# A change to a kernel

A Trainium2 kernel in Tile. Each change is traced through the code before it is run; then its result is given, and at the end why.

## The inputs

From the reference program:

~~~python
D_MODEL = 1024
BATCH = 1
SEQ = 1024
DEPTH = 1
D_SSM = 1024
D_ATTN = 1024
D_MIX = D_SSM + D_ATTN
SSM_HEAD_DIM = 64
SSM_HEADS = D_SSM // SSM_HEAD_DIM
SSM_GROUPS = 2
SSM_HPG = SSM_HEADS // SSM_GROUPS
D_STATE = 128
D_CONV = 5
CHUNK = 128
CONV_CH = D_SSM + 2 * SSM_GROUPS * D_STATE
ATTN_HEAD_DIM = 64
ATTN_HEADS = D_ATTN // ATTN_HEAD_DIM
KV_HEADS = 4
Q_PER_KV = ATTN_HEADS // KV_HEADS
WINDOW = 128
BLK = 128
NUM_BUCKETS = 32
MAX_DISTANCE = 128
MAX_EXACT = 8
EPS = 1e-6
NEG_INF = -1e30
PROJ_SIZES = [
    D_SSM,
    CONV_CH,
    2 * SSM_HEADS,
    ATTN_HEADS * ATTN_HEAD_DIM,
    KV_HEADS * ATTN_HEAD_DIM,
    KV_HEADS * ATTN_HEAD_DIM,
    D_ATTN,
]
D_PROJ = int(sum(PROJ_SIZES))
PROJ_SPLITS = [int(s) for s in np.cumsum(PROJ_SIZES)[:-1]]
kernel_name = "hymba_ssd_swa_bidir_layer"
_drawn_inputs = setup_inputs
def setup_inputs(seed: int = 0) -> dict:
    key = jax.random.key(seed)
    ks = jax.random.split(key, 16)
    f32 = jnp.float32
    x = jax.random.normal(ks[0], (BATCH, SEQ, D_MODEL), f32)
    norm_in_g = 1.0 + 0.02 * jax.random.normal(ks[1], (D_MODEL,), f32)
    w_in = jax.random.normal(ks[2], (D_MODEL, D_PROJ), f32) * D_MODEL ** -0.5
    conv_w = jax.random.normal(ks[3], (D_CONV, CONV_CH), f32) * D_CONV ** -0.5
    conv_b = 0.02 * jax.random.normal(ks[4], (CONV_CH,), f32)
    dt0 = jnp.exp(jax.random.uniform(ks[5], (2, SSM_HEADS), f32,
                                     math.log(1e-3), math.log(1e-1)))
    dt_bias = dt0 + jnp.log(-jnp.expm1(-dt0))
    a_log = jnp.log(jax.random.uniform(ks[6], (2, SSM_HEADS), f32, 1.0, 16.0))
    d_skip = 1.0 + 0.1 * jax.random.normal(ks[7], (SSM_HEADS,), f32)
    ssd_norm_g = 1.0 + 0.02 * jax.random.normal(ks[8], (D_SSM,), f32)
    rel_bias = 0.1 * jax.random.normal(ks[9], (NUM_BUCKETS, ATTN_HEADS), f32)
    sink = 0.5 * jax.random.normal(ks[10], (ATTN_HEADS,), f32)
    attn_norm_g = 1.0 + 0.02 * jax.random.normal(ks[11], (D_ATTN,), f32)
    w_out = jax.random.normal(ks[12], (DEPTH, D_MIX, D_MODEL), f32) * D_MIX ** -0.5
    final_norm_g = 1.0 + 0.02 * jax.random.normal(ks[13], (D_MODEL,), f32)
    return {"x": x, "norm_in_g": norm_in_g, "w_in": w_in, "conv_w": conv_w,
            "conv_b": conv_b, "dt_bias": dt_bias, "a_log": a_log, "d_skip": d_skip,
            "ssd_norm_g": ssd_norm_g, "rel_bias": rel_bias, "sink": sink,
            "attn_norm_g": attn_norm_g, "w_out": w_out, "final_norm_g": final_norm_g}
def setup_inputs(seed=0):
    import zlib
    import numpy as np
    out = dict(_drawn_inputs(seed))
    spreads = {}
    factors = {'conv_b': 3.514,
     'ssd_norm_g': 6.181,
     'sink': 8.0,
     'attn_norm_g': 5.653,
     'final_norm_g': 2.738}
    for name, (base, spread) in spreads.items():
        noise = np.random.default_rng([zlib.crc32(name.encode()), seed]).standard_normal(out[name].shape)
        drawn = base * np.exp(spread * noise) if base else spread * noise
        out[name] = __import__('jax').numpy.asarray(drawn.astype(out[name].dtype))
    for name, factor in factors.items():
        out[name] = (out[name] * factor).astype(out[name].dtype)
    return out
~~~

## The kernel

This version passes the check below.

~~~python
from contextlib import ExitStack
import numpy as np
import concourse.bass as bass
import concourse.tile as tile
from concourse import bass_utils, mybir
from concourse.masks import make_identity
from concourse._compat import with_exitstack
F32 = mybir.dt.float32
F32R = mybir.dt.float32r
AF = mybir.ActivationFunctionType
ALU = mybir.AluOpType
PSUM = bass.MemoryType.PSUM
P = 128
S = 1024
D = 1024
NSB = S // P
NKB = D // P
H2 = S // 2
NG = 2
HPG = 8
NH = 16
NKV = 4
EPS = 1e-6
NEG = -1e30
XBC0, Z0, Q0, K0, GA0 = 0, 12, 20, 28, 30
NBLK = 38
@with_exitstack
def kernel_body(
    ctx: ExitStack,
    tc: tile.TileContext,
    x: bass.AP,
    w_blk: bass.AP,
    w_vdt: bass.AP,
    w_out: bass.AP,
    prm: bass.AP,
    dt_bias: bass.AP,
    a_log: bass.AP,
    d_skip: bass.AP,
    sink: bass.AP,
    rel_bias: bass.AP,
    fin_g: bass.AP,
    c_tri: bass.AP,
    c_hot: bass.AP,
    out: bass.AP,
    dbg=None,
):
    nc = tc.nc
    V, A, G, T = nc.vector, nc.scalar, nc.gpsimd, nc.tensor
    def scratch(name, shape, dt):
        if dbg is not None and name in dbg:
            return dbg[name]
        return tc.dram_tile(shape, dt, name=name)
    cs_d = scratch("cs_d", [2, P, P], F32)
    vec_d = scratch("vec_d", [NH, 512], F32)
    rep_d = scratch("rep_d", [NH, P, 512], F32)
    z_d = scratch("z_d", [8, P, S], F32)
    ga_d = scratch("ga_d", [8, P, S], F32)
    q_d = scratch("q_d", [2, NKV, 64, 16, 4, 64], F32)
    k_d = scratch("k_d", [2, NKV, 64, S], F32)
    v_d = scratch("v_d", [NKV, NSB, P, P], F32)
    yb_d = scratch("yb_d", [NG, NSB, P, 512], F32)
    y_d = scratch("y_d", [2, NSB, P, NG, 512], F32)
    rd_d = scratch("rd_d", [NKV, 2, 16, P], F32)
    o_d = scratch("o_d", [2, NSB, P, 8, P], F32)
    def pool(stack, name, bufs=1, **kw):
        return stack.enter_context(
            tc.tile_pool(name=name, bufs=bufs, reuse_waits="tile", **kw))
    const = pool(ctx, "const", side="left")
    psum = pool(ctx, "psum", space=PSUM)
    def bank(tag):
        return psum.tile([P, 512], F32, tag=tag, name=tag,
                         bufs={"mm": 3, "t": 2, "s": 2, "y": 1}[tag])
    prm_sb = const.tile([P, 96], F32, name="prm_sb")
    nc.sync.dma_start(out=prm_sb, in_=prm)
    g_in = prm_sb[:, 0:8]
    ssd_g = prm_sb[:, 80:88]
    att_g = prm_sb[:, 88:96]
    ident = const.tile([P, P], F32, name="ident")
    make_identity(nc, ident)
    nhalf = const.tile([P, 16], F32, name="nhalf")
    G.memset(nhalf, -0.5)
    ones = const.tile([P, P], F32, name="ones")
    G.memset(ones, 1.0)
    cw = prm_sb[:, 8:80]
    V.tensor_scalar(out=cw, in0=cw, scalar1=0.5, scalar2=None, op0=ALU.mult)
    dt = const.tile([P, 2, NSB, NH], F32, name="dt")
    cst = const.tile([P, 2, NSB, NH], F32, name="cst")
    ecs = const.tile([P, 2, NSB, NH], F32, name="ecs")
    wst = const.tile([P, 2, NSB, NH], F32, name="wst")
    dec = const.tile([P, 2, NSB, NH], F32, name="dec")
    ssq = const.tile([P, NG, NSB], F32, name="ssq")
    snk = const.tile([P, NH // 2], F32, name="snk")
    for a in range(2):
        r = sink[a:a + 1]
        nc.sync.dma_start(out=snk[a * 64:(a + 1) * 64],
                          in_=bass.AP(tensor=r.tensor, offset=r.offset, ap=[[0, 64], [2, NH // 2]]))
    nsnk = const.tile([P, NH // 2], F32, name="nsnk")
    V.tensor_scalar(out=nsnk, in0=snk, scalar1=-1.0, scalar2=None, op0=ALU.mult)
    def rsqrt(dst, src, scale, eps):
        n = src.shape[1]
        V.tensor_scalar(out=dst, in0=src, scalar1=scale, scalar2=eps, op0=ALU.mult, op1=ALU.add)
        G.tensor_tensor(out=dst, in0=dst, in1=nhalf[:, 0:n], op=ALU.pow)
    pa = ctx.enter_context(ExitStack())
    hp = pool(pa, "hp", side="left")
    wp = pool(pa, "wp", bufs=2, side="left")
    hhi = [hp.tile([P, NKB, H2], F32R, name=f"hhi{i}") for i in range(2)]
    hlo = [hp.tile([P, NKB, H2], F32R, name=f"hlo{i}") for i in range(2)]
    nsplit = [0]
    def load_split(src, shape, wpool, tag="w", eng=None):
        raw = wpool.tile(shape, F32, tag=tag + "raw", name=tag + "raw")
        nc.sync.dma_start(out=raw, in_=src)
        hi = wpool.tile(shape, F32R, tag=tag + "hi", name=tag + "hi")
        lo = wpool.tile(shape, F32R, tag=tag + "lo", name=tag + "lo")
        A.activation(out=hi, in_=raw, func=AF.Copy)
        nsplit[0] += 1
        eng = eng or (G if nsplit[0] % 3 == 0 else V)
        eng.tensor_tensor(out=lo, in0=raw, in1=hi.bitcast(F32), op=ALU.subtract)
        return hi, lo
    def proj_half(ws, sh):
        hi, lo = ws
        ps = bank("mm")
        n = 0
        for kb in range(NKB):
            for l, r in ((hi, hhi), (hi, hlo), (lo, hhi)):
                T.matmul(ps, lhsT=l[:, kb, :], rhs=r[sh][:, kb, :],
                         start=(n == 0), stop=(n == 3 * NKB - 1))
                n += 1
        return ps
    def proj_T(blk):
        if blk in early:
            yield from enumerate(early.pop(blk))
        else:
            ws = load_split(w_blk[blk], [P, NKB, P], wp)
            for sh in range(2):
                yield sh, proj_half(ws, sh)
    ev = pool(pa, "ev", bufs=2, side="left")
    cpc = ctx.enter_context(ExitStack())
    cp = pool(cpc, "cp", bufs=2, side="left")
    ssd = ctx.enter_context(ExitStack())
    gp = pool(ssd, "gp", side="right")
    def group_tiles():
        return (gp.tile([P, S], F32, tag="BT", name="BT"), gp.tile([P, S], F32, tag="CT", name="CT"),
                gp.tile([P, NSB, P], F32, tag="Bk", name="Bk"), gp.tile([P, NSB, 512], F32, tag="xk", name="xk"))
    tiles = group_tiles()
    s1c = ExitStack()
    s1 = pool(s1c, "s1", side="right")
    pre, early = {}, {}
    xts = [cp.tile([P, S + 4], F32, tag="pad", name="xt0")[:, 0:D]]
    xts += [tiles[3][:, 2 * i:2 * i + 2, :].rearrange("p b e -> p (b e)") for i in range(4)]
    xts += [tiles[2].rearrange("p b e -> p (b e)"), tiles[1], tiles[0]]
    for sb, xt in enumerate(xts):
        nc.sync.dma_start(out=xt, in_=x[sb * P:(sb + 1) * P, :])
        if sb == 3:
            pre[XBC0 + 8] = load_split(w_blk[XBC0 + 8], [P, NKB, P], wp, eng=G)
        if sb == 5:
            pre[XBC0 + 10] = load_split(w_blk[XBC0 + 10], [P, NKB, P], wp, eng=G)
    whi, wlo = load_split(w_vdt, [P, NKB, 288], s1, tag="wv", eng=G)
    for sh in range(2):
        banks = [bank(t) for t in (("mm", "mm", "mm", "t", "t", "s", "s", "y") if sh == 0 else "tstsytst")]
        for j, xt in enumerate(xts[4 * sh:4 * sh + 4]):
            junk = cp.tile([P, D], F32, tag="acc", name="junk")
            ss = s1.tile([P, 1], F32, tag="ss", name="ss", bufs=8)
            A.activation(out=junk, in_=xt, func=AF.Square, accum_out=ss)
            rs = s1.tile([P, 1], F32, tag="rs", name="rs", bufs=8)
            rsqrt(rs, ss, 1.0 / D, EPS)
            V.tensor_scalar(out=xt, in0=xt, scalar1=rs, scalar2=None, op0=ALU.mult)
            if sh == 0:
                for kb in range(NKB):
                    T.transpose(banks[kb][:, j * P:(j + 1) * P], xt[:, kb * P:(kb + 1) * P], ident)
        for kb in range(NKB):
            ps = banks[kb]
            if sh == 1:
                for j in range(4):
                    T.transpose(ps[:, j * P:(j + 1) * P], xts[4 * sh + j][:, kb * P:(kb + 1) * P], ident)
            A.activation(out=hhi[sh][:, kb, :], in_=ps, func=AF.Copy, scale=g_in[:, kb:kb + 1])
            V.scalar_tensor_tensor(out=hlo[sh][:, kb, :], in0=ps, scalar=g_in[:, kb:kb + 1],
                                   in1=hhi[sh][:, kb, :].bitcast(F32),
                                   op0=ALU.mult, op1=ALU.subtract)
        for blk, ws in pre.items():
            early.setdefault(blk, []).append(proj_half(ws, sh))
    dsb = gp.tile([P, NH], F32, name="dsb")
    nc.sync.dma_start(out=dsb, in_=bass.AP(tensor=d_skip.tensor, offset=d_skip.offset, ap=[[0, P], [1, NH]]))
    msk = gp.tile([P, 2, P], F32, name="msk")
    nc.sync.dma_start(out=msk, in_=c_tri)
    def conv(blk, dst):
        pad = cp.tile([P, S + 4], F32, tag="pad", name="pad")
        G.memset(pad[:, 0:2], 0.0)
        G.memset(pad[:, S + 2:S + 4], 0.0)
        for sh, ps in proj_T(XBC0 + blk):
            A.activation(out=pad[:, 2 + sh * H2:2 + (sh + 1) * H2], in_=ps, func=AF.Copy)
        acc = cp.tile([P, S], F32, tag="acc", name="acc")
        A.activation(out=acc, in_=pad[:, 0:S], func=AF.Identity,
                     scale=cw[:, blk * 6:blk * 6 + 1], bias=cw[:, blk * 6 + 5:blk * 6 + 6])
        for k in range(1, 5):
            V.scalar_tensor_tensor(out=acc, in0=pad[:, k:k + S], scalar=cw[:, blk * 6 + k:blk * 6 + k + 1],
                                   in1=acc, op0=ALU.mult, op1=ALU.add)
        th = pad[:, 0:S]
        A.activation(out=th, in_=acc, func=AF.Tanh)
        V.scalar_tensor_tensor(out=dst, in0=th, scalar=1.0, in1=acc, op0=ALU.add, op1=ALU.mult)
    def to_tokens(src, dst):
        for sh in range(2):
            ps = bank("t")
            for j in range(4):
                c = sh * 4 + j
                T.transpose(ps[:, j * P:(j + 1) * P], src[:, c * P:(c + 1) * P], ident)
            A.activation(out=dst[:, sh * 4:(sh + 1) * 4, :],
                         in_=ps.rearrange("p (c e) -> p c e", c=4), func=AF.Copy)
    def conv_bc(g, BT, CT, Bk):
        conv(8 + g, BT)
        to_tokens(BT, Bk)
        conv(10 + g, CT)
    conv_bc(0, *tiles[:3])
    with s1c:
        dtb = s1.tile([P, 32], F32, name="dtb")
        nc.sync.dma_start(out=dtb, in_=bass.AP(tensor=dt_bias.tensor, offset=dt_bias.offset, ap=[[0, P], [1, 32]]))
        Ab = s1.tile([P, 32], F32, name="Ab")
        nc.sync.dma_start(out=Ab, in_=bass.AP(tensor=a_log.tensor, offset=a_log.offset, ap=[[0, P], [1, 32]]))
        A.activation(out=Ab, in_=Ab, func=AF.Exp)
        tri = s1.tile([P, 2, P], F32, name="tri")
        nc.sync.dma_start(out=tri, in_=c_tri)
        dtr = s1.tile([P, NSB, 32], F32, name="dtr")
        for sb in range(NSB):
            sh, j = divmod(sb, 4)
            ps = bank("mm")
            n = 0
            for kb in range(NKB):
                for l, r in ((hhi, whi), (hlo, whi), (hhi, wlo)):
                    T.matmul(ps[:, 0:288], lhsT=l[sh][:, kb, j * P:(j + 1) * P], rhs=r[:, kb, :],
                             start=(n == 0), stop=(n == 3 * NKB - 1))
                    n += 1
            V.tensor_tensor(out=dtr[:, sb, :], in0=ps[:, 0:32], in1=dtb, op=ALU.add)
            vt = s1.tile([P, NKV, 2, 64], F32R, tag="vt", name="vt", bufs=2)
            pv = ps[:, 32:288].rearrange("p (k d) -> p k d", k=NKV)
            A.activation(out=vt[:, :, 0, :], in_=pv, func=AF.Copy)
            V.tensor_tensor(out=vt[:, :, 1, :], in0=pv, in1=vt[:, :, 0, :].bitcast(F32), op=ALU.subtract)
            nc.sync.dma_start(out=v_d[:, sb].rearrange("k t c -> t k c"),
                              in_=vt.bitcast(F32).rearrange("p k a d -> p k (a d)"))
        u = dtr.rearrange("p c k -> p (c k)")
        t1 = s1.tile([P, 256], F32, name="t1")
        t2 = s1.tile([P, 256], F32, name="t2")
        t3 = s1.tile([P, 256], F32, name="t3")
        V.scalar_tensor_tensor(out=t1, in0=u, scalar=-1.0, in1=u, op0=ALU.mult, op1=ALU.max)
        A.activation(out=t1, in_=t1, func=AF.Exp, scale=-1.0)
        V.tensor_scalar(out=t2, in0=t1, scalar1=2.0, scalar2=None, op0=ALU.add)
        V.reciprocal(out=t2, in_=t2)
        V.tensor_tensor(out=t1, in0=t1, in1=t2, op=ALU.mult)
        V.tensor_tensor(out=t2, in0=t1, in1=t1, op=ALU.mult)
        V.tensor_scalar(out=t3, in0=t2, scalar1=1.0 / 17, scalar2=None, op0=ALU.mult)
        for k in (15, 13, 11, 9, 7, 5, 3):
            V.scalar_tensor_tensor(out=t3, in0=t3, scalar=1.0 / k, in1=t2, op0=ALU.add, op1=ALU.mult)
        V.scalar_tensor_tensor(out=t3, in0=t3, scalar=1.0, in1=t1, op0=ALU.add, op1=ALU.mult)
        V.tensor_scalar(out=t2, in0=u, scalar1=0.0, scalar2=None, op0=ALU.max)
        av = s1.tile([P, 2, NSB, NH], F32, name="av")
        t3v = t3.rearrange("p (c k) -> p c k", k=32)
        t2v = t2.rearrange("p (c k) -> p c k", k=32)
        for d in range(2):
            V.scalar_tensor_tensor(out=dt[:, d], in0=t3v[:, :, d * NH:(d + 1) * NH], scalar=2.0,
                                   in1=t2v[:, :, d * NH:(d + 1) * NH], op0=ALU.mult, op1=ALU.add)
            V.scalar_tensor_tensor(
                out=av[:, d], in0=dt[:, d], scalar=-1.0,
                in1=Ab[:, d * NH:(d + 1) * NH].unsqueeze(1).broadcast_to([P, NSB, NH]),
                op0=ALU.mult, op1=ALU.mult)
        ps = bank("t")
        for d in range(2):
            T.matmul(ps[:, d * P:(d + 1) * P], lhsT=av[:, d].rearrange("p c h -> p (c h)"),
                     rhs=tri[:, d, :], start=True, stop=True)
        csT = s1.tile([P, 2, P], F32, name="csT")
        V.tensor_copy(csT, ps[:, 0:256].rearrange("p (d l) -> p d l", d=2))
        nc.sync.dma_start(out=cs_d.rearrange("d c l -> c d l"), in_=csT)
        ps = bank("t")
        for d in range(2):
            T.transpose(ps[:, d * P:(d + 1) * P], csT[:, d, :], ident)
        cf = cst.rearrange("p d c h -> p (d c h)")
        V.tensor_copy(cf, ps[:, 0:256])
        A.activation(out=ecs.rearrange("p d c h -> p (d c h)"), in_=cf, func=AF.Exp)
        ps = bank("t")
        T.matmul(ps[:, 0:256], lhsT=ones, rhs=av.rearrange("p d c h -> p (d c h)"), start=True, stop=True)
        A.activation(out=dec.rearrange("p d c h -> p (d c h)"), in_=ps[:, 0:256], func=AF.Exp)
        V.tensor_tensor(out=t1, in0=ps[:, 0:256], in1=cf, op=ALU.subtract)
        A.activation(out=t1, in_=t1, func=AF.Exp)
        V.tensor_tensor(out=wst.rearrange("p d c h -> p (d c h)"), in0=t1,
                        in1=dt.rearrange("p d c h -> p (d c h)"), op=ALU.mult)
        rb = s1.tile([64, NH], F32, name="rb")
        G.memset(rb, NEG)
        nc.sync.dma_start(out=rb[0:32], in_=rel_bias)
        hot = s1.tile([33, 512], F32, name="hot")
        nc.sync.dma_start(out=hot, in_=c_hot)
        ps = bank("t")
        T.matmul(ps[0:NH, :], lhsT=rb[0:33, :], rhs=hot, start=True, stop=True)
        vec = s1.tile([NH, 512], F32, name="vec")
        V.tensor_copy(vec, ps[0:NH, :])
        nc.sync.dma_start(out=vec_d, in_=vec)
        for kv in range(NKV):
            r = vec_d[4 * kv:4 * kv + 4, :]
            nc.sync.dma_start(out=rep_d[4 * kv:4 * kv + 4],
                              in_=bass.AP(tensor=r.tensor, offset=r.offset, ap=[[512, 4], [0, P], [1, 512]]))
    def fill_gate(blk, dst):
        for sh, ps in proj_T(blk):
            th = ev.tile([P, H2], F32, tag="hi", name="gth")
            A.activation(out=th, in_=ps, func=AF.Tanh, scale=0.5)
            zt = ev.tile([P, H2], F32, tag="lo", name="gz")
            V.scalar_tensor_tensor(out=zt, in0=th, scalar=1.0, in1=ps, op0=ALU.add, op1=ALU.mult)
            nc.sync.dma_start(out=dst[:, sh * H2:(sh + 1) * H2], in_=zt)
            yield
    def fill_qk(blk, store, scale):
        for sh, ps in proj_T(blk):
            hi = ev.tile([P, H2], F32R, tag="hi", name="qhi")
            lo = ev.tile([P, H2], F32R, tag="lo", name="qlo")
            A.activation(out=hi, in_=ps, func=AF.Copy, scale=scale)
            V.scalar_tensor_tensor(out=lo, in0=ps, scalar=scale, in1=hi.bitcast(F32),
                                   op0=ALU.mult, op1=ALU.subtract)
            for i, t in enumerate((hi.bitcast(F32), lo.bitcast(F32))):
                store(i, sh, t)
            yield
    def store_k(b):
        def store(i, sh, t):
            nc.sync.dma_start(out=k_d[i, 2 * b:2 * b + 2].rearrange("h d s -> (h d) s")[:, sh * H2:(sh + 1) * H2], in_=t)
        return store
    def store_q(b):
        def store(i, sh, t):
            for j in range(2):
                nc.sync.dma_start(out=q_d[i, b // 2, :, 8 * sh:8 * sh + 8, 2 * (b % 2) + j, :],
                                  in_=t[j * 64:(j + 1) * 64, :].rearrange("d (c q) -> d c q", q=64))
        return store
    PRE, RATE0, RATE1 = 12, 1, 1.2
    fillers = [(fill_gate, (Z0 + b, z_d[b])) for b in range(8)]
    for b in range(2):
        fillers.append((fill_qk, (K0 + b, store_k(b), 1.0)))
    for b in range(0, 8, 2):
        fillers += [(fill_qk, (Q0 + c, store_q(c), 0.125)) for c in (b, b + 1)]
        fillers += [(fill_gate, (GA0 + c, ga_d[c])) for c in (b, b + 1)]
    halves_left = (None for f, a in fillers for _ in f(*a))
    RATES = (1, 1, 1, 1)
    credit = [0]
    def fill(rate):
        credit[0] += rate
        while credit[0] >= 1:
            next(halves_left)
            credit[0] -= 1
    sp = pool(ssd, "sp", bufs=2, side="right")
    def hb(t, d, c, g):
        return t[:, d, c, g * HPG:(g + 1) * HPG]
    def bc(t, n):
        return t.unsqueeze(2).broadcast_to([P, HPG, n])
    def v3(t):
        return t.rearrange("p (h d) -> p h d", h=HPG)
    for g in range(NG):
        if g > 0:
            tiles = group_tiles()
            conv_bc(g, *tiles[:3])
        BT, CT, Bk, xk = tiles
        for b in range(4):
            cv = cp.tile([P, S], F32, tag="acc", name="cv")
            conv(4 * g + b, cv)
            to_tokens(cv, xk[:, :, b * P:(b + 1) * P])
        def weighted(c, d):
            xd = sp.tile([P, 512], F32, tag="xd", name="xd")
            G.tensor_tensor(out=v3(xd), in0=v3(xk[:, c, :]), in1=bc(hb(wst, d, c, g), 64), op=ALU.mult)
            return xd
        def advance(Sold, c, d):
            ps = bank("s")
            T.matmul(ps, lhsT=Bk[:, c, :], rhs=weighted(c, d), start=True, stop=True)
            Sn = sp.tile([P, 512], F32, tag=f"S{d}", name=f"S{d}")
            if Sold is None:
                A.activation(out=Sn, in_=ps, func=AF.Copy)
            else:
                G.tensor_tensor(out=v3(Sn), in0=v3(Sold), in1=bc(hb(dec, d, c, g), 64), op=ALU.mult)
                V.tensor_tensor(out=Sn, in0=Sn, in1=ps, op=ALU.add)
            return Sn
        def y_off(Sx, c, d, dst):
            ps = bank("s")
            T.matmul(ps, lhsT=CT[:, c * P:(c + 1) * P], rhs=Sx, start=True, stop=True)
            V.tensor_tensor(out=v3(dst), in0=v3(ps), in1=bc(hb(ecs, d, c, g), 64), op=ALU.mult)
        Sb = None
        for c in range(NSB - 1, -1, -1):
            yb = sp.tile([P, 512], F32, tag="yb", name="yb")
            G.tensor_tensor(out=v3(yb), in0=v3(xk[:, c, :]),
                            in1=bc(dsb[:, g * HPG:(g + 1) * HPG], 64), op=ALU.mult)
            if Sb is not None:
                yo = sp.tile([P, 512], F32, tag="yo", name="yo", bufs=1)
                y_off(Sb, c, 1, yo)
                G.tensor_tensor(out=yb, in0=yb, in1=yo, op=ALU.add)
            nc.sync.dma_start(out=yb_d[g, c], in_=yb)
            if c > 0:
                Sb = advance(Sb, c, 1)
            fill(RATES[2 * g])
        Sf = None
        def scores(c):
            cb = []
            for d in range(2):
                t = sp.tile([P, HPG, P], F32, tag=f"cb{d}", name=f"cb{d}", bufs=1 + d)
                r = cs_d[d, c * NH + g * HPG:c * NH + (g + 1) * HPG, :]
                nc.sync.dma_start(out=t, in_=bass.AP(tensor=r.tensor, offset=r.offset,
                                                     ap=[[0, P], [P, HPG], [1, P]]))
                cb.append(t)
            ps = bank("t")
            T.matmul(ps[:, 0:P], lhsT=BT[:, c * P:(c + 1) * P], rhs=CT[:, c * P:(c + 1) * P],
                     start=True, stop=True)
            CB = sp.tile([P, 2, P], F32, tag="CB", name="CB")
            for d in range(2):
                V.tensor_tensor(out=CB[:, d, :], in0=ps[:, 0:P], in1=msk[:, d, :], op=ALU.mult)
            E = sp.tile([P, HPG, P], F32, tag="E", name="E")
            G.tensor_tensor(out=E, in0=cb[0], in1=bc(hb(cst, 0, c, g), P), op=ALU.subtract)
            M = sp.tile([P, HPG, P], F32, tag="M", name="M")
            G.tensor_tensor(out=M, in0=CB[:, 0, :].unsqueeze(1).broadcast_to([P, HPG, P]),
                            in1=bc(hb(dt, 0, c, g), P), op=ALU.mult)
            for h in range(HPG):
                hh = g * HPG + h
                V.scalar_tensor_tensor(out=E[:, h, :], in0=cb[1][:, h, :], scalar=cst[:, 1, c, hh:hh + 1],
                                       in1=E[:, h, :], op0=ALU.subtract, op1=ALU.min)
                V.scalar_tensor_tensor(out=M[:, h, :], in0=CB[:, 1, :], scalar=dt[:, 1, c, hh:hh + 1],
                                       in1=M[:, h, :], op0=ALU.mult, op1=ALU.add)
            A.activation(out=E, in_=E, func=AF.Exp)
            V.tensor_tensor(out=M, in0=M, in1=E, op=ALU.mult)
            return M
        sqs = sp.tile([P, NSB, P], F32, tag="sqs", name="sqs", bufs=1)
        Mn = scores(0)
        for c in range(NSB):
            M = Mn
            if c < NSB - 1:
                Mn = scores(c + 1)
            yb = sp.tile([P, 512], F32, tag="yb", name="yb")
            nc.sync.dma_start(out=yb, in_=yb_d[g, c])
            if Sf is not None:
                yo = sp.tile([P, 512], F32, tag="yo", name="yo", bufs=1)
                y_off(Sf, c, 0, yo)
                G.tensor_tensor(out=yb, in0=yb, in1=yo, op=ALU.add)
            py = bank("y")
            for h in range(HPG):
                T.matmul(py[:, h * 64:(h + 1) * 64], lhsT=M[:, h, :],
                         rhs=xk[:, c, h * 64:(h + 1) * 64], start=True, stop=True)
            V.tensor_tensor(out=yb, in0=py, in1=yb, op=ALU.add)
            if c < NSB - 1:
                Sf = advance(Sf, c, 0)
            zt = sp.tile([P, 4, P], F32, tag="zt", name="zt", bufs=1)
            nc.sync.dma_start(out=zt, in_=z_d[g * 4:(g + 1) * 4, :, c * P:(c + 1) * P].rearrange("b p s -> p b s"))
            ps = bank("t")
            for b in range(4):
                T.transpose(ps[:, b * P:(b + 1) * P], yb[:, b * P:(b + 1) * P], ident)
            yg = sp.tile([P, 512], F32, tag="yg", name="yg", bufs=1)
            V.tensor_tensor(out=yg, in0=ps, in1=zt.rearrange("p b s -> p (b s)"), op=ALU.mult)
            yh = sp.tile([P, 512], F32R, tag="yh", name="yh", bufs=1)
            yl = sp.tile([P, 512], F32R, tag="yl", name="yl", bufs=1)
            A.activation(out=yh, in_=yg, func=AF.Copy)
            V.tensor_tensor(out=yl, in0=yg, in1=yh.bitcast(F32), op=ALU.subtract)
            nc.sync.dma_start(out=y_d[0, c, :, g, :], in_=yh.bitcast(F32))
            nc.sync.dma_start(out=y_d[1, c, :, g, :], in_=yl.bitcast(F32))
            A.activation(out=yg, in_=yg, func=AF.Square)
            G.tensor_tensor(out=yg[:, 0:256], in0=yg[:, 0:256], in1=yg[:, 256:512], op=ALU.add)
            G.tensor_tensor(out=sqs[:, c, :], in0=yg[:, 0:P], in1=yg[:, P:256], op=ALU.add)
            fill(RATES[2 * g + 1])
        ps = bank("t")
        for c in range(NSB):
            T.matmul(ps[:, c:c + 1], lhsT=sqs[:, c, :], rhs=ones[:, 0:1], start=True, stop=True)
        V.tensor_copy(ssq[:, g, :], ps[:, 0:NSB])
    ssd.close()
    rs_s = const.tile([P, NG, NSB], F32, name="rs_s")
    rsqrt(rs_s.rearrange("p g c -> p (g c)"), ssq.rearrange("p g c -> p (g c)"), 1.0 / 512, 4 * EPS)
    def load_raw(rp, kb):
        raw = rp.tile([P, D], F32, tag="oraw", name="oraw", bufs=2)
        nc.sync.dma_start(out=raw, in_=w_out[kb * P:(kb + 1) * P, :])
        return raw
    def split_wout(wo, raw, gain, eng=V):
        hi = wo.tile([P, D], F32R, tag="ohi", name="ohi", bufs=6)
        lo = wo.tile([P, D], F32R, tag="olo", name="olo", bufs=6)
        A.activation(out=hi, in_=raw, func=AF.Copy, scale=gain)
        eng.scalar_tensor_tensor(out=lo, in0=raw, scalar=gain, in1=hi.bitcast(F32),
                               op0=ALU.mult, op1=ALU.subtract)
        return hi, lo
    def load_y(yp, src, n):
        r = []
        for hl in range(2):
            t = yp.tile([P, n * P], F32R, tag=f"y{hl}", name=f"y{hl}")
            nc.sync.dma_start(out=t.bitcast(F32), in_=src[hl])
            r.append(t)
        return r
    def oproj(ps, y, ws, dh):
        n = 0
        last = 3 * len(ws) - 1
        for kb, (hi, lo) in enumerate(ws):
            for l, r in ((y[0], hi), (y[1], hi), (y[0], lo)):
                T.matmul(ps, lhsT=l[:, kb * P:(kb + 1) * P], rhs=r[:, dh * 512:(dh + 1) * 512],
                         start=(n == 0), stop=(n == last))
                n += 1
    accs = []
    SWITCH = 9
    ONPOOL = ()
    SPLIT1 = (6, 9, 11, 13)
    def out_units(wo):
        raws = [load_raw(wo, kb) for kb in range(2)]
        def weight(kb):
            raw = raws.pop(0)
            w = split_wout(wo, raw, ssd_g[:, kb:kb + 1], G if kb in ONPOOL else V)
            if kb + 2 < 8:
                raws.append(load_raw(wo, kb + 2))
            return w
        def load(g, sb):
            return load_y(wo, [y_d[hl, sb, :, g, :] for hl in range(2)], 4)
        ws = [[weight(kb) for kb in range(4)], []]
        todo = [(g, sb) for g in range(NG) for sb in range(NSB)]
        nxt = load(*todo[0])
        yield
        n = 0
        for i, (g, sb) in enumerate(todo):
            y, nxt = nxt, load(*todo[i + 1]) if i + 1 < len(todo) else None
            if g == 0:
                accs.append(wo.tile([P, D], F32, tag="acc", name="acc", bufs=NSB))
                nc.sync.dma_start(out=accs[sb], in_=x[sb * P:(sb + 1) * P, :])
            while g == 1 and len(ws[1]) < 4:
                ws[1].append(weight(4 + len(ws[1])))
            for dh in range(2):
                ps = bank("mm")
                oproj(ps, y, ws[g], dh)
                a = accs[sb][:, dh * 512:(dh + 1) * 512]
                V.scalar_tensor_tensor(out=a, in0=ps, scalar=rs_s[:, g, sb:sb + 1], in1=a,
                                       op0=ALU.mult, op1=ALU.add)
                if n in SPLIT1:
                    ws[1].append(weight(4 + len(ws[1])))
                n += 1
                yield
    cpc.close()
    fill(PRE)
    atc = ctx.enter_context(ExitStack())
    sqp = pool(ctx, "sqp", side="right")
    sqa = sqp.tile([P, NSB, P], F32, name="sqa")
    at = pool(atc, "at", bufs=2, side="right")
    def load_kv(kv):
        khh = at.tile([P, S], F32R, tag="khh", name="khh")
        kll = at.tile([P, S], F32R, tag="kll", name="kll")
        for t, hl in ((khh, 0), (kll, 1)):
            for half in range(2):
                nc.sync.dma_start(out=t[half * 64:(half + 1) * 64, :].bitcast(F32), in_=k_d[hl, kv])
        vt = at.tile([P, NSB, P], F32R, tag="vt", name="vt")
        nc.sync.dma_start(out=vt.bitcast(F32), in_=v_d[kv].rearrange("b t c -> t b c"))
        bias = at.tile([P, 2, 448], F32, tag="bias", name="bias")
        for h in range(4):
            r = rep_d[kv * 4 + h, 0:1, 63:511]
            nc.sync.dma_start(out=bias[(h % 2) * 64:(h % 2 + 1) * 64, h // 2, :],
                              in_=bass.AP(tensor=r.tensor, offset=r.offset, ap=[[511, 64], [1, 448]]))
        return khh, kll, vt, bias
    kvs = {}
    lgs = [at.tile([P, 2, 2, 384], F32, name=f"lg{i}", bufs=1) for i in range(2)]
    for t in lgs:
        G.memset(t[:, :, 0, 320:384], 0.0)
        G.memset(t[:, :, 1, 0:64], 0.0)
    def window(qb):
        T0, T1 = max(qb - 1, 0), min(qb + 2, NSB)
        return T0, T1 - T0, (T0 - (qb - 1)) * P
    halves = {}
    def half_tiles(kv, hf):
        sm = sqp.tile([P, 16], F32, tag="sm", name="sm", bufs=2)
        og = sqp.tile([P, 2, H2], F32, tag="og", name="og", bufs=2)
        return sm, og
    def softmax(kv, qb):
        if kv not in kvs:
            kvs[kv] = load_kv(kv)
        khh, kll, vt, bias = kvs[kv]
        qt = at.tile([P, 2, 4, 64], F32R, tag="qt", name="qt", bufs=3)
        for hl in range(2):
            nc.sync.dma_start(out=qt[hl * 64:(hl + 1) * 64].bitcast(F32), in_=q_d[hl, kv, :, 2 * qb:2 * qb + 2])
        lg = lgs[(kv * NSB + qb) % 2]
        nm = at.tile([P, 4], F32, tag="nm", name="nm", bufs=3)
        if qb % 4 == 0:
            halves[kv, qb // 4] = half_tiles(kv, qb // 4)
        smh = halves[kv, qb // 4][0].rearrange("p (b c s) -> p b c s", b=2, c=4)
        sm = smh[:, :, qb % 4, :]
        for hp in range(2):
            sk = slice(2 * kv + hp, 2 * kv + hp + 1)
            for sub in range(2):
                k = 2 * hp + sub
                c0, c1 = ((128, 384) if qb == 0 else (0, 256) if qb == NSB - 1 else
                          (64 * sub, 64 * sub + 320))
                N, b0, k0 = c1 - c0, 64 + c0 - 64 * sub, (qb - 1) * P + c0
                ps = bank("s")
                for i, kt in enumerate((khh, kll)):
                    T.matmul(ps[:, 0:N], lhsT=qt[:, sub, 2 * hp:2 * hp + 2, :],
                             rhs=kt[:, k0:k0 + N], start=(i == 0), stop=(i == 1))
                l = lg[:, hp, sub, c0:c1]
                V.tensor_tensor_reduce(out=l, in0=ps[:, 0:N], in1=bias[:, hp, b0:b0 + N],
                                       scale=-1.0, scalar=nsnk[:, sk], op0=ALU.add, op1=ALU.min,
                                       accum_out=nm[:, k:k + 1])
                A.activation(out=l, in_=l, func=AF.Exp, scale=-1.0,
                             bias=nm[:, k:k + 1], accum_out=sm[:, hp, sub:sub + 1])
        n2 = nm.rearrange("p (b s) -> p b s", b=2)
        V.tensor_tensor(out=n2, in0=n2, in1=snk[:, 2 * kv:2 * kv + 2].unsqueeze(2).broadcast_to([P, 2, 2]),
                        op=ALU.add)
        A.activation(out=nm, in_=nm, func=AF.Exp)
        V.tensor_tensor(out=sm, in0=sm, in1=n2, op=ALU.add)
        V.reciprocal(out=sm, in_=sm)
        return lg
    def weigh(kv, qb, lg):
        vt = kvs[kv][2]
        T0, nt, bo = window(qb)
        po = bank("y")
        def pv(i, ph, pl):
            for j, r in enumerate((ph, pl)):
                ins = T.matmul(po, lhsT=vt[:, T0 + i, :], rhs=r,
                               start=(i == 0 and j == 0), stop=(i == nt - 1 and j == 1))
            return ins
        prev = None
        for i in range(nt):
            ps = bank("t")
            for k in range(4):
                T.transpose(ps[:, k * P:(k + 1) * P], lg[:, k // 2, k % 2, bo + i * P:bo + (i + 1) * P], ident)
            ph = at.tile([P, 512], F32R, tag="ph", name="ph", bufs=3)
            pl = at.tile([P, 512], F32R, tag="pl", name="pl", bufs=3)
            A.activation(out=ph, in_=ps, func=AF.Copy)
            V.tensor_tensor(out=pl, in0=ps, in1=ph.bitcast(F32), op=ALU.subtract)
            if prev is not None:
                pv(*prev)
            prev = (i, ph, pl)
        last = pv(*prev)
        pov = po.rearrange("p (b s a q) -> p b s a q", b=2, s=2, a=2)
        c = qb % 4
        og = halves[kv, qb // 4][1][:, :, c * P:(c + 1) * P].rearrange("p b (s q) -> p b s q", s=2)
        A.activation(out=og[0:64], in_=pov[64:128, :, :, 0, :], func=AF.Copy)
        A.activation(out=og[64:128], in_=pov[0:64, :, :, 1, :], func=AF.Copy)
        V.tensor_tensor(out=og[0:64], in0=pov[0:64, :, :, 0, :], in1=og[0:64], op=ALU.add)
        V.tensor_tensor(out=og[64:128], in0=pov[64:128, :, :, 1, :], in1=og[64:128], op=ALU.add)
        return last
    def gate(kv, hf):
        sm, og = halves[kv, hf]
        gt = sqp.tile([P, 2, H2], F32, tag="gt", name="gt")
        nc.sync.dma_start(out=gt, in_=ga_d[2 * kv:2 * kv + 2, :, hf * H2:(hf + 1) * H2].rearrange("b p s -> p b s"))
        ps = bank("t")
        T.transpose(ps[0:16, 0:P], sm, ident)
        rdt = sqp.tile([16, P], F32, tag="rdt", name="rdt")
        A.activation(out=rdt, in_=ps[0:16, 0:P], func=AF.Copy)
        nc.sync.dma_start(out=rd_d[kv, hf], in_=rdt)
        rdb = sqp.tile([P, 2, H2], F32, tag="rdb", name="rdb")
        for a in range(2):
            r = rd_d[kv, hf, 0:1, a * 64:a * 64 + 64]
            nc.sync.dma_start(out=rdb[a * 64:(a + 1) * 64].rearrange("p j (c q) -> p (j c) q", c=8),
                              in_=bass.AP(tensor=r.tensor, offset=r.offset, ap=[[0, 64], [P, 16], [1, 64]]))
        G.tensor_tensor(out=gt, in0=gt, in1=rdb, op=ALU.mult)
        G.tensor_tensor(out=og, in0=og, in1=gt, op=ALU.mult)
        G.tensor_tensor(out=gt, in0=og, in1=og, op=ALU.mult)
        sq = sqa[:, 4 * hf:4 * hf + 4, :].rearrange("p c s -> p (c s)")
        if kv == 0:
            G.tensor_tensor(out=sq, in0=gt[:, 0, :], in1=gt[:, 1, :], op=ALU.add)
        else:
            G.tensor_tensor(out=sq, in0=sq, in1=gt[:, 0, :], op=ALU.add)
            G.tensor_tensor(out=sq, in0=sq, in1=gt[:, 1, :], op=ALU.add)
        oh = sqp.tile([P, 2, H2], F32R, tag="oh", name="oh")
        G.tensor_copy(oh, og)
        G.tensor_tensor(out=og, in0=og, in1=oh.bitcast(F32), op=ALU.subtract)
        return kv, hf, oh, og
    def store_o(kv, hf, oh, og):
        for hl, t in enumerate((oh.bitcast(F32), og)):
            for j in range(2):
                nc.sync.dma_start(out=o_d[hl, 4 * hf:4 * hf + 4, :, 2 * kv + j, :].rearrange("c p s -> p c s"),
                                  in_=t[:, j, :].rearrange("p (c s) -> p c s", c=4))
    steps = [(kv, qb) for kv in range(NKV) for qb in range(NSB)]
    lg = softmax(*steps[0])
    units = halves_left
    per, credit, last = RATE0, 0, None
    for n, st in enumerate(steps):
        cur = lg
        if n + 1 < len(steps):
            lg = softmax(*steps[n + 1])
        before = last
        last = weigh(*st, cur)
        if st[1] % 4 == 3:
            res = gate(st[0], st[1] // 4)
            if n < len(steps) - 1:
                store_o(*res)
        if n == SWITCH:
            for _ in halves_left:
                pass
            pa.close()
            wo = pool(ctx, "wo", bufs=2, side="left")
            units, per, credit = out_units(wo), RATE1, 0
        with ExitStack() as order:
            if before is not None:
                order.enter_context(tc.issue_after(before.ins))
            credit += per
            while credit >= 1:
                next(units, None)
                credit -= 1
    for _ in units:
        pass
    rs_a = const.tile([P, NSB], F32, name="rs_a")
    def rs_half(hf):
        ps = bank("t")
        for j in range(4):
            T.matmul(ps[:, j:j + 1], lhsT=sqa[:, 4 * hf + j, :], rhs=ones[:, 0:1], start=True, stop=True)
        rsqrt(rs_a[:, 4 * hf:4 * hf + 4], ps[:, 0:4], 1.0 / D, 4 * EPS)
    wsa = [split_wout(wo, load_raw(wo, 8 + kb), att_g[:, kb:kb + 1]) for kb in range(2)]
    rs_half(0)
    atc.close()
    fp = pool(ctx, "fp", bufs=2, side="right")
    wsa += [split_wout(fp, load_raw(fp, 8 + kb), att_g[:, kb:kb + 1]) for kb in range(2, 8)]
    fg = fp.tile([P, D], F32, name="fg", bufs=1)
    nc.sync.dma_start(out=fg, in_=bass.AP(tensor=fin_g.tensor, offset=fin_g.offset, ap=[[0, P], [1, D]]))
    for sb in range(NSB):
        if sb == 1:
            store_o(*res)
        if sb == 4:
            rs_half(1)
        y = load_y(fp, [o_d[hl, sb].rearrange("p b s -> p (b s)") for hl in range(2)], 8)
        fin = accs[sb]
        if sb < NSB - 1:
            cuts = [(0, 0, 512), (1, 0, 512)]
        else:
            cuts = [(0, 0, 512), (1, 0, 256), (1, 256, 512)]
        ss = fp.tile([P, 3], F32, tag="fss", name="fss")
        for i, (dh, c0, c1) in enumerate(cuts):
            if c0 == 0:
                ps = bank("mm")
                oproj(ps, y, wsa, dh)
            a = fin[:, dh * 512 + c0:dh * 512 + c1]
            V.scalar_tensor_tensor(out=a, in0=ps[:, c0:c1], scalar=rs_a[:, sb:sb + 1], in1=a,
                                   op0=ALU.mult, op1=ALU.add)
            sq = fp.tile([P, 512], F32, tag="fsq", name="fsq")
            A.activation(out=sq[:, 0:c1 - c0], in_=a, func=AF.Square, accum_out=ss[:, i:i + 1])
        rs = fp.tile([P, 1], F32, tag="frs", name="frs")
        V.tensor_tensor(out=rs, in0=ss[:, 0:1], in1=ss[:, 1:2], op=ALU.add)
        if sb < NSB - 1:
            rsqrt(rs, rs, 1.0 / D, EPS)
            V.scalar_tensor_tensor(out=fin, in0=fin, scalar=rs, in1=fg, op0=ALU.mult, op1=ALU.mult)
            nc.sync.dma_start(out=out[sb * P:(sb + 1) * P, :], in_=fin)
        else:
            V.tensor_tensor(out=rs, in0=rs, in1=ss[:, 2:3], op=ALU.add)
            rsqrt(rs, rs, 1.0 / D, EPS)
            for eng, c0, c1 in ((G, 0, 512), (V, 512, 768), (V, 768, D)):
                eng.tensor_tensor(out=fin[:, c0:c1], in0=fin[:, c0:c1], in1=fg[:, c0:c1], op=ALU.mult)
            V.tensor_scalar(out=fin[:, 512:D], in0=fin[:, 512:D], scalar1=rs, scalar2=None, op0=ALU.mult)
            nc.sync.dma_start(out=out[sb * P:(sb + 1) * P, 512:D], in_=fin[:, 512:D])
            A.activation(out=fin[:, 0:512], in_=fin[:, 0:512], func=AF.Copy, scale=rs)
            nc.scalar.dma_start(out=out[sb * P:(sb + 1) * P, 0:512], in_=fin[:, 0:512])
def _constants():
    tri = np.zeros((P, 2, P), np.float32)
    j = np.arange(P)
    tri[:, 0, :] = j[:, None] <= j[None, :]
    tri[:, 1, :] = j[:, None] >= j[None, :]
    steps = np.array([1, 2, 3, 4, 5, 6, 7, 8, 12, 16, 23, 32, 46, 64, 91])
    hot = np.zeros((33, 512), np.float32)
    for i in range(511):
        rel = i - 255
        n = abs(rel)
        row = 32 if n > 128 else int((steps <= n).sum()) + (16 if rel > 0 else 0)
        hot[row, i] = 1.0
    return tri, hot
def _layout(inputs):
    w = np.asarray(inputs["w_in"])
    cols = lambda a, n: w[:, a:a + n]
    blk = np.concatenate([cols(1024, 1536), cols(0, 1024), cols(2592, 1024), cols(3616, 256), cols(4128, 1024)], 1)
    blk = np.ascontiguousarray(blk.reshape(NKB, P, NBLK, P).transpose(2, 1, 0, 3))
    vdt = np.concatenate([cols(2560, 32), cols(3872, 256)], 1)
    vdt = np.ascontiguousarray(vdt.reshape(NKB, P, 288).transpose(1, 0, 2))
    pk = lambda n: np.asarray(inputs[n]).reshape(-1, P).T
    cwb = np.concatenate([np.asarray(inputs["conv_w"]), np.asarray(inputs["conv_b"])[None]], 0)
    cwb = cwb.reshape(6, 12, P).transpose(2, 1, 0).reshape(P, 72)
    prm = np.ascontiguousarray(np.concatenate([pk("norm_in_g"), cwb, pk("ssd_norm_g"), pk("attn_norm_g")], 1))
    tri, hot = _constants()
    c = lambda n: np.ascontiguousarray(np.asarray(inputs[n]))
    return {
        "x": c("x").reshape(S, D), "w_blk": blk, "w_vdt": vdt, "w_out": c("w_out").reshape(2 * D, D),
        "prm": prm, "dt_bias": c("dt_bias"), "a_log": c("a_log"), "d_skip": c("d_skip"), "sink": c("sink"),
        "rel_bias": c("rel_bias"), "fin_g": c("final_norm_g"), "c_tri": tri, "c_hot": hot,
    }
def kernel(**inputs):
    import concourse.bacc as _bacc
    import concourse.tile as _tile
    from concourse import mybir as _mybir
    from concourse.bass_utils import run_bass_kernel_spmd as _run
    nc = _bacc.Bacc("TRN2", target_bir_lowering=False, num_devices=1)
    arrays, args = {}, []
    for name, a in _layout(inputs).items():
        arrays[f"in_{name}_dram"] = a
        args.append(nc.dram_tensor(f"in_{name}_dram", a.shape, _mybir.dt.from_np(a.dtype), kind="ExternalInput").ap())
    args.append(nc.dram_tensor("out_0_dram", (S, D), _mybir.dt.float32, kind="ExternalOutput").ap())
    with _tile.TileContext(nc, schedule_with_timeline_sim=True) as tc:
        kernel_body(tc, *args)
    r = _run(nc, [arrays], core_ids=[0])
    return r.results[0]["out_0_dram"].reshape(1, S, D)
~~~

## The check

Each version is built for the chip and then run in the instruction-level simulator with its race detector on. The run must end, and the outputs must be finite and agree with the reference within bounds. A version can fail by a data race, a semaphore race, a deadlock, NaN or inf, wrong values, a read of memory that it has not written, or a refusal by the build. The simulator fills memory that was never written with NaN and refuses most reads of bytes that still belong to an earlier tile. Tile gives a tile its slot at its first write; tiles of one tag take their slots in the order in which the code first writes them, while other ready work may be reordered; a deadlock over slots is found when the kernel is built. The race detector takes semaphore waits and drains, with what follows from them, as order. Queue order serves between TensorE's matmuls and transposes, except in the row-tile case below; on another engine it does not order a compute instruction's write after an earlier compute instruction's read, whatever the distance. It also counts as data races, when nothing orders them, two engines on one PSUM bank and 32-partition quadrant, reads included; two matmuls from different row tiles of one tiling mode into one bank and quadrant; and two Pool instructions in which different Q7 cores both read or both write the same 16 partitions, the cores being counted from each operand's start partition. A wait on an engine's compute instruction covers its earlier compute instructions. Most reads of SBUF or PSUM bytes last written under another tensor's name are refused, padding included.

## Change 1, to the kernel above

~~~diff
--- before.py
+++ after.py
@@ -532,20 +532,17 @@
                 nc.sync.dma_start(out=t[half * 64:(half + 1) * 64, :].bitcast(F32), in_=k_d[hl, kv])
         vt = at.tile([P, NSB, P], F32R, tag="vt", name="vt")
         nc.sync.dma_start(out=vt.bitcast(F32), in_=v_d[kv].rearrange("b t c -> t b c"))
-        bias = at.tile([P, 2, 448], F32, tag="bias", name="bias")
+        bias = at.tile([P, 2, 320], F32, tag="bias", name="bias")
         for h in range(4):
-            r = rep_d[kv * 4 + h, 0:1, 63:511]
+            r = rep_d[kv * 4 + h, 0:1, 127:447]
             nc.sync.dma_start(out=bias[(h % 2) * 64:(h % 2 + 1) * 64, h // 2, :],
-                              in_=bass.AP(tensor=r.tensor, offset=r.offset, ap=[[511, 64], [1, 448]]))
+                              in_=bass.AP(tensor=r.tensor, offset=r.offset, ap=[[511, 64], [1, 320]]))
         return khh, kll, vt, bias
     kvs = {}
-    lgs = [at.tile([P, 2, 2, 384], F32, name=f"lg{i}", bufs=1) for i in range(2)]
-    for t in lgs:
-        G.memset(t[:, :, 0, 320:384], 0.0)
-        G.memset(t[:, :, 1, 0:64], 0.0)
-    def window(qb):
-        T0, T1 = max(qb - 1, 0), min(qb + 2, NSB)
-        return T0, T1 - T0, (T0 - (qb - 1)) * P
+    vz = [at.tile([P, NSB, P], F32R, name=f"vz{i}", bufs=1) for i in range(2)]
+    for half, t in enumerate(vz):
+        G.memset(t[(1 - half) * 64:(2 - half) * 64].bitcast(F32), 0.0)
+    lgs = [at.tile([P, 2, 640], F32, name=f"lg{i}", bufs=1) for i in range(2)]
     halves = {}
     def half_tiles(kv, hf):
         sm = sqp.tile([P, 16], F32, tag="sm", name="sm", bufs=2)
@@ -568,15 +565,16 @@
             sk = slice(2 * kv + hp, 2 * kv + hp + 1)
             for sub in range(2):
                 k = 2 * hp + sub
-                c0, c1 = ((128, 384) if qb == 0 else (0, 256) if qb == NSB - 1 else
-                          (64 * sub, 64 * sub + 320))
-                N, b0, k0 = c1 - c0, 64 + c0 - 64 * sub, (qb - 1) * P + c0
+                f0, f1 = 64 * sub, 64 * sub + 320
+                c0, c1 = (128, 384) if qb == 0 else (0, 256) if qb == NSB - 1 else (f0, f1)
+                d0, d1 = max(f0, c0), min(f1, c1)
+                k0 = (qb - 1) * P + c0
                 ps = bank("s")
                 for i, kt in enumerate((khh, kll)):
-                    T.matmul(ps[:, 0:N], lhsT=qt[:, sub, 2 * hp:2 * hp + 2, :],
-                             rhs=kt[:, k0:k0 + N], start=(i == 0), stop=(i == 1))
-                l = lg[:, hp, sub, c0:c1]
-                V.tensor_tensor_reduce(out=l, in0=ps[:, 0:N], in1=bias[:, hp, b0:b0 + N],
+                    T.matmul(ps[:, 0:c1 - c0], lhsT=qt[:, sub, 2 * hp:2 * hp + 2, :],
+                             rhs=kt[:, k0:k0 + c1 - c0], start=(i == 0), stop=(i == 1))
+                l = lg[:, hp, 320 * sub + d0 - f0:320 * sub + d1 - f0]
+                V.tensor_tensor_reduce(out=l, in0=ps[:, d0 - c0:d1 - c0], in1=bias[:, hp, d0 - f0:d1 - f0],
                                        scale=-1.0, scalar=nsnk[:, sk], op0=ALU.add, op1=ALU.min,
                                        accum_out=nm[:, k:k + 1])
                 A.activation(out=l, in_=l, func=AF.Exp, scale=-1.0,
@@ -590,27 +588,43 @@
         return lg
     def weigh(kv, qb, lg):
         vt = kvs[kv][2]
-        T0, nt, bo = window(qb)
+        if qb == 0:
+            for half, t in enumerate(vz):
+                h = slice(half * 64, (half + 1) * 64)
+                nc.sync.dma_start(out=t[h].bitcast(F32), in_=v_d[kv, :, h].rearrange("b t c -> t b c"))
         po = bank("y")
-        def pv(i, ph, pl):
-            for j, r in enumerate((ph, pl)):
-                ins = T.matmul(po, lhsT=vt[:, T0 + i, :], rhs=r,
-                               start=(i == 0 and j == 0), stop=(i == nt - 1 and j == 1))
-            return ins
-        prev = None
-        for i in range(nt):
+        lo, hi = qb > 0, qb < NSB - 1
+        groups = [[(256, 384 if lo else 320)],
+                  [(0, 128, 0, qb - 1)] * lo + [(128, 256, 0, qb)],
+                  [(384, 512, 1, qb)] + [(512, 640, 1, qb + 1)] * hi]
+        tr = []
+        for group in groups:
             ps = bank("t")
-            for k in range(4):
-                T.transpose(ps[:, k * P:(k + 1) * P], lg[:, k // 2, k % 2, bo + i * P:bo + (i + 1) * P], ident)
-            ph = at.tile([P, 512], F32R, tag="ph", name="ph", bufs=3)
-            pl = at.tile([P, 512], F32R, tag="pl", name="pl", bufs=3)
-            A.activation(out=ph, in_=ps, func=AF.Copy)
-            V.tensor_tensor(out=pl, in0=ps, in1=ph.bitcast(F32), op=ALU.subtract)
-            if prev is not None:
-                pv(*prev)
-            prev = (i, ph, pl)
-        last = pv(*prev)
-        pov = po.rearrange("p (b s a q) -> p b s a q", b=2, s=2, a=2)
+            n, w = 256 * len(group), max(g[1] - g[0] for g in group)
+            for i, g in enumerate(group):
+                for hp in range(2):
+                    T.transpose(ps[0:g[1] - g[0], i * 256 + hp * P:i * 256 + (hp + 1) * P],
+                                lg[:, hp, g[0]:g[1]], ident)
+            tag, cols, bufs = ("m", 256, 2) if group is groups[0] else ("", 512, 3)
+            ph = at.tile([P, cols], F32R, tag="ph" + tag, name="ph", bufs=bufs)
+            pl = at.tile([P, cols], F32R, tag="pl" + tag, name="pl", bufs=bufs)
+            A.activation(out=ph[0:w, 0:n], in_=ps[0:w, 0:n], func=AF.Copy)
+            V.tensor_tensor(out=pl[0:w, 0:n], in0=ps[0:w, 0:n], in1=ph[0:w, 0:n].bitcast(F32), op=ALU.subtract)
+            tr.append((ph, pl))
+        prods = []
+        for n in (1, 2):
+            prods += [(g[2], vt[:, g[3], :], n, i * 256) for i, g in enumerate(groups[n])]
+        w = P if lo else 64
+        if hi:
+            prods.append((0, vz[0][0:w, qb + 1, :], 0, 0))
+        if lo:
+            prods.append((1, vz[1][:, qb - 1, :], 0, 0))
+        for n, (sub, v, i, c) in enumerate(prods):
+            for j in range(2):
+                last = T.matmul(po[:, sub * 256:(sub + 1) * 256], lhsT=v,
+                                rhs=tr[i][j][0:v.shape[0], c:c + 256],
+                                start=n == 0 and j == 0, stop=n == len(prods) - 1 and j == 1)
+        pov = po.rearrange("p (s b a q) -> p b s a q", s=2, b=2, a=2)
         c = qb % 4
         og = halves[kv, qb // 4][1][:, :, c * P:(c + 1) * P].rearrange("p b (s q) -> p b s q", s=2)
         A.activation(out=og[0:64], in_=pov[64:128, :, :, 0, :], func=AF.Copy)
~~~

### Trace

1. Hunks in the diff's order.
 - `load_kv`: `bias` shrinks from [P,2,448] to [P,2,320], and its source slice moves from 63:511 to 127:447.
 - The gap memsets and `window` go. Two F32R tiles `vz0`/`vz1` [P,8,128] (bufs 1) arrive, half of each memset to zero. `lg` becomes [P,2,640].
 - `softmax`: the window is clipped to d0:d1, and the `ps` and `bias` slices follow it.
 - `weigh`: `vz` DMAs at qb==0; three transpose groups on bank tag "t"; new tags `phm`/`plm` (256 columns, 2 bufs); one accumulation over bank "y" split into columns 0:256 (sub 0) and 256:512 (sub 1); `pov` is regrouped as (s b a q).

2. Bias index. Before, the column was 63 + 64 + c0 - 64·sub = 127 + (c0 - f0). Now it is 127 + (d0 - f0). The two are equal for the same window column. The largest slice is 0:320, which fits the tile. The row step 511 is unchanged, and the last source element in a [128,512] block is 127 + 63·511 + 319 = 32639, inside 65536. The bias tile is filled by four DMAs covering both 64-row halves and both `h // 2` planes.

3. Does clipping drop any live key? Sub 0 at qb=0 loses window columns 320:384. Column 320 is key offset 192 from the block start, and the farthest query is 63, so the distance is 129. `row = 32 if n > 128` gives NEG there. Sub 1 at qb=7 loses columns 0:64; column 63 is key -65 against query 64, distance 129 again. Only masked keys go, so the minimum and the sum are unchanged.

4. `lg` writes by step.
 - qb=0: sub 0 has d=128:320, so `lg` 128:320; sub 1 has d=128:384, so 384:640. `ps` slices are 0:192 and 0:256 of 256 columns.
 - qb=3: 0:320 and 320:640, `ps` 0:320.
 - qb=7: sub 0 0:256; sub 1 d=64:256, so 320:512, with `ps` 64:256.

5. `lg` reads by step.
 - qb=0: (256,320), (128,256), (384,512), (512,640). All were written in that step.
 - qb=3: (256,384), (0,128), (128,256), (384,512), (512,640). All written.
 - qb=7: (256,384), (0,128), (128,256), (384,512). Columns 256:320 were not written in this step. Is that unwritten memory? kv·8+7 is odd, so the tile is `lgs[1]`, which qb=1, 3 and 5 wrote over 0:640. The stale values are finite exponentials under the same tensor. After the transpose they lie in rows 0:64 of group 0, and at qb=7 only `vz[1]` uses that group. Its rows 0:64 are memset to zero, so they add 0.

6. Group 0 meaning. Rows 0:64 are sub 0 against tokens 0..63 of block qb+1; rows 64:128 are sub 1 against tokens 64..127 of block qb-1. `vz[0]` holds V in rows 0:64 and zero in 64:128 (`t[(1 - half) * 64:(2 - half) * 64]`, half 0). `vz[1]` is the mirror. The product pairs are (sub 0, `vz[0]`, qb+1) and (sub 1, `vz[1]`, qb-1): right. At qb=0, w=64, and `vz[0][0:64]` meets `tr` rows 0:64, exactly the rows evacuated by `ph[0:w, 0:n]`.

7. Other groups. At qb=0 group 1 has one entry, n=256 and c=0; at qb=3 it has two, c=0 and 256. At qb=7 group 2 has one. Each read `c:c+256` lies within n. All tokens of each sub's window are covered once.

8. Accumulation in `po`. At qb=3 there are six products. Only n=0, j=0 has start, on columns 0:256 over 128 partitions. Does sub 1, with no start of its own, add to old sums? The Trainium skill's PSUM page says `first_mm` clears bits over the whole 2 KiB bank in the written quadrants, and a later group on disjoint columns overwrites where its bits are clear. The first sub 1 matmul therefore overwrites, and later ones add. That page also says `last_mm` has no observable effect, so sub 0 lacking its own stop changes no value. Both halves get at least one product at every qb.

9. That needs the start matmul issued first. Both subs write the one tile `po`; Tile keeps queue order between two TensorE instructions in one bank. Bank "t" has two buffers, and group 2 must also wait for the evacuation of group 0 or group 1, so group 1's operands likely arrive earlier anyway.

10. Row tiles. The K=64 matmul at qb=0 is the only row tile of its height in `po`, starting at row 0; the rest use all 128 rows. No two different row tiles of one mode meet in the bank. The 64-row transpose output resembles `ps[0:16, 0:P]` in `gate`.

11. `vz` reloads. At weigh(1,0) the DMA rewrites rows that weigh(0,7) read. The tiles are persistent and the accesses tracked, so Tile adds the PE-to-DMA wait. The zero half is never rewritten. `v_d[kv, :, h]` to "t b c" gives [64,8,128], matching `t[h]`.

12. Output mapping. `po` column = sub·256 + hp·128 + a·64 + q, since the transposed rows of `lg[:, hp]` run over (a,q). `"p (s b a q) -> p b s a q"` matches, and the `og` lines keep their shapes.

13. Slots. `ph` and `pl` take two of three per step, `phm` and `plm` one of two, each released by that step's own matmuls. Bank "t" group 2 waits for the two evacuations of group 0 or of group 1, which need nothing later. `last` is still the final matmul that `issue_after` uses. No cycle appears.

14. Space, bytes per partition. `at`: K and V 24576, bias 5120, `lg` 10240, `qt` 6144, `nm` 96, `ph`/`pl` 12288, `phm`/`plm` 4096, `vz` 8192, total 70752. `sqp` is 25216 and `const` about 6.8 KB. Before SWITCH `pa` adds 65536+24576+8192 = 98304; afterwards `wo` adds 8192+49152+8192+32768 = 98304. The sum is about 201 KB against about 212,800, some 11.8 KB free.

15. Legality of the new writes. The Pool memsets go through `bitcast(F32)` to SBUF at partitions 64 and 0. F32R matmuls then read those zeros. Existing F32R operands are written as F32R by compute, or through a bitcast by DMA; a bitcast memset is new here. The Trainium skill does not say whether a builder check objects, and zero is exact in either form. `V.tensor_tensor` takes one PSUM input, `ps`, with `ph` in SBUF.

16. Weighing. No certain fault was found. The riskiest access is the stale 256:320 at qb=7, closed by the zero memset of `vz[1][0:64]`; next comes the single start over two column halves, closed by the bank-wide clear. The bitcast memset leaves a small doubt about the build. The forecast is that the version passes.

Verdict before the run: it passes the check (chance of passing: 77 in 100).

### Result

The version passed the check.

## Why change 1 passed

A near version failed with a data race:

~~~text
PsumBankConflict: PSUM bank conflict (core 0): PE WRITE(y_4637) and the earlier PE WRITE(y_4637) both use PSUM bank 7, partitions 0-31, and nothing orders them: the earlier instruction is PE instruction #2338 and engine PE is only synchronized with PE instructions through #2337. PSUM collision: two Tensor Engine matmuls from different row tiles (stationary operands at SBUF partitions 0 and 64, tiling mode 64x128) write the same PSUM bank quadrant (partitions 0-127 and 0-127) without ordering. The PE array runs different row tiles of one tiling mode concurrently; on trn2 this is NRT error 1004 (PSUM_COLLISION) at 4 or more fp32 columns per matmul and silently wrong sums at 1-2 columns.
[cut]
~~~

From that version to this one:

~~~diff
--- before.py
+++ after.py
@@ -540,4 +540,7 @@
         return khh, kll, vt, bias
     kvs = {}
+    vz = [at.tile([P, NSB, P], F32R, name=f"vz{i}", bufs=1) for i in range(2)]
+    for half, t in enumerate(vz):
+        G.memset(t[(1 - half) * 64:(2 - half) * 64].bitcast(F32), 0.0)
     lgs = [at.tile([P, 2, 640], F32, name=f"lg{i}", bufs=1) for i in range(2)]
     halves = {}
@@ -586,4 +589,8 @@
     def weigh(kv, qb, lg):
         vt = kvs[kv][2]
+        if qb == 0:
+            for half, t in enumerate(vz):
+                h = slice(half * 64, (half + 1) * 64)
+                nc.sync.dma_start(out=t[h].bitcast(F32), in_=v_d[kv, :, h].rearrange("b t c -> t b c"))
         po = bank("y")
         lo, hi = qb > 0, qb < NSB - 1
@@ -599,17 +606,22 @@
                     T.transpose(ps[0:g[1] - g[0], i * 256 + hp * P:i * 256 + (hp + 1) * P],
                                 lg[:, hp, g[0]:g[1]], ident)
-            ph = at.tile([P, 512], F32R, tag="ph", name="ph", bufs=4)
-            pl = at.tile([P, 512], F32R, tag="pl", name="pl", bufs=4)
+            tag, cols, bufs = ("m", 256, 2) if group is groups[0] else ("", 512, 3)
+            ph = at.tile([P, cols], F32R, tag="ph" + tag, name="ph", bufs=bufs)
+            pl = at.tile([P, cols], F32R, tag="pl" + tag, name="pl", bufs=bufs)
             A.activation(out=ph[0:w, 0:n], in_=ps[0:w, 0:n], func=AF.Copy)
             V.tensor_tensor(out=pl[0:w, 0:n], in0=ps[0:w, 0:n], in1=ph[0:w, 0:n].bitcast(F32), op=ALU.subtract)
             tr.append((ph, pl))
-        prods = [(0, qb + 1, 0, 0, 0, 64)] * hi
+        prods = []
         for n in (1, 2):
-            prods += [(g[2], g[3], n, i * 256, 0, P) for i, g in enumerate(groups[n])]
-        prods += [(1, qb - 1, 0, 0, 64, P)] * lo
-        for n, (sub, t, i, c, p0, p1) in enumerate(prods):
+            prods += [(g[2], vt[:, g[3], :], n, i * 256) for i, g in enumerate(groups[n])]
+        w = P if lo else 64
+        if hi:
+            prods.append((0, vz[0][0:w, qb + 1, :], 0, 0))
+        if lo:
+            prods.append((1, vz[1][:, qb - 1, :], 0, 0))
+        for n, (sub, v, i, c) in enumerate(prods):
             for j in range(2):
-                last = T.matmul(po[:, sub * 256:(sub + 1) * 256], lhsT=vt[p0:p1, t, :],
-                                rhs=tr[i][j][p0:p1, c:c + 256],
+                last = T.matmul(po[:, sub * 256:(sub + 1) * 256], lhsT=v,
+                                rhs=tr[i][j][0:v.shape[0], c:c + 256],
                                 start=n == 0 and j == 0, stop=n == len(prods) - 1 and j == 1)
         pov = po.rearrange("p (s b a q) -> p b s a q", s=2, b=2, a=2)
~~~

The easiest place to break is group 0. Its transposed rows 0:64 belong to sub 0 and rows 64:128 to sub 1, and both must be added into the one bank `po`.

The near version cut the stationary operand to match, `lhsT=vt[p0:p1, t, :]`, with `(0, qb + 1, 0, 0, 0, 64)` and `(1, qb - 1, 0, 0, 64, P)`. The message reports stationary operands at SBUF partitions 0 and 64, mode 64x128, both writing bank 7 of `y_4637` unordered. These are likely those two products, since no other printed operand of `po` starts at partition 64. Their disjoint column halves did not help. The deciding rule is in the message and on the PSUM page: queue order does not hold between different row tiles of one tiling mode in one bank and quadrant.

Here every operand starts at partition 0. `vz[1][:, qb - 1, :]` spans all 128 rows, and the foreign half is zero by `G.memset(t[(1 - half) * 64:(2 - half) * 64].bitcast(F32), 0.0)`. The `vz[0]` product spans 128 rows too, except at qb 0, where `w = P if lo else 64` leaves one 64-row tile position, and no product at row 64 exists. Those zeros also cancel the stale `lg` columns 256:320 at qb 7.

The trace in hindsight. The forecast was right. Step 10 decides it: the only 64-row product starts at row 0, so "No two different row tiles of one mode meet in the bank". The near version's message shows this was the live hazard, although step 16 ranked the stale columns and the single start above it. Recounting the index 32639, the slices at qb 0, 3 and 7, the six products at qb 3, and the byte sums 70752, 25216 and 98304 gives the same numbers. The pass settles step 15's doubt over the bitcast memset for the build and simulator, and likewise the stale finite columns of step 5. A chip run is not run.

To carry over. When a matmul's contraction is cut to part of the partitions, list the start partition and the tiling mode of every stationary operand that writes the same PSUM bank and quadrant: row tiles of one tiling mode at 0 and 64 are not ordered by the queue even on disjoint columns, while a full-height operand padded with written zeros stays in queue order.
